# TensorE ordering of weight transposes and value products in the attention phase

A Trainium2 kernel in raw Bass, reviewed for correctness before it was run.

## The reference

~~~python
import jax
import jax.numpy as jnp
from jax import lax
import numpy as np
D_MODEL = 1024
BATCH = 1
SEQ = 1024
DEPTH = 1
CHUNK = 64
D_MIX = D_MODEL
HEAD_DIM = 64
D_A = D_MIX // 2
D_B = D_MIX - D_A
N_HEADS_A = D_A // HEAD_DIM
N_HEADS_B = D_B // HEAD_DIM
N_IDX_HEADS = 16
IDX_DIM = 64
TOPK_MAX = 256
ROPE_THETA = 500000.0
ROT_DIM = HEAD_DIM // 4
IDX_ROT_DIM = IDX_DIM // 4
RET_THETA = 10000.0
Q_BLOCK = 128
N_GROUPS = 4
EXPERTS_PER_GROUP = 8
N_EXPERTS = N_GROUPS * EXPERTS_PER_GROUP
TOP_K_FINE = 2
D_EXPERT = D_MODEL // 2
MOE_BLOCK = 128
EPS = 1e-6
SPLITS = (D_A, D_A, D_A, N_IDX_HEADS * IDX_DIM, IDX_DIM, N_IDX_HEADS, D_B, D_B, D_B, D_B)
D_IN = sum(SPLITS)
kernel_name = 'hybrid_dsa_retention_hmoe_block'
def rmsnorm(x, g):
    xf = x.astype(jnp.float32)
    xf = xf * lax.rsqrt(jnp.mean(xf * xf, axis=-1, keepdims=True) + EPS)
    return xf.astype(x.dtype) * g
def rope(x, pos, rot_dim, theta):
    half = rot_dim // 2
    inv_freq = theta ** (-jnp.arange(half, dtype=jnp.float32) / half)
    ang = pos.astype(jnp.float32)[:, :, None, None] * inv_freq
    cos, sin = jnp.cos(ang), jnp.sin(ang)
    xr = x[..., :rot_dim].astype(jnp.float32)
    x1, x2 = xr[..., :half], xr[..., half:]
    rot = jnp.concatenate([x1 * cos - x2 * sin, x2 * cos + x1 * sin], axis=-1).astype(x.dtype)
    return jnp.concatenate([rot, x[..., rot_dim:]], axis=-1)
def dsa_attention(q, k, v, q_idx, k_idx, w_idx):
    B, S = q.shape[0], q.shape[1]
    k_top = min(TOPK_MAX, S // 4)
    n_blk = S // Q_BLOCK
    key_chunk = jnp.arange(S) // CHUNK
    def to_blocks(t):
        return t.reshape((B, n_blk, Q_BLOCK) + t.shape[2:]).swapaxes(0, 1)
    def block(xs):
        i, qb, qib, wb = xs
        q_chunk = (i * Q_BLOCK + jnp.arange(Q_BLOCK)) // CHUNK
        dots = jnp.einsum('bqhe,bse->bqhs', qib, k_idx, preferred_element_type=jnp.float32)
        score = jnp.einsum('bqh,bqhs->bqs', wb.astype(jnp.float32), jax.nn.relu(dots * IDX_DIM ** -0.5))
        admissible = key_chunk[None, :] <= q_chunk[:, None]
        score = jnp.where(admissible[None], score, -jnp.inf)
        _, sel = lax.top_k(score, k_top)
        k_sel = jax.vmap(lambda kk, ii: kk[ii])(k, sel)
        v_sel = jax.vmap(lambda vv, ii: vv[ii])(v, sel)
        valid = key_chunk[sel] <= q_chunk[None, :, None]
        logits = jnp.einsum('bqhd,bqkhd->bqhk', qb, k_sel, preferred_element_type=jnp.float32) * HEAD_DIM ** -0.5
        logits = jnp.where(valid[:, :, None, :], logits, -1e30)
        p = jax.nn.softmax(logits, axis=-1).astype(v.dtype)
        return jnp.einsum('bqhk,bqkhd->bqhd', p, v_sel)
    out = lax.map(block, (jnp.arange(n_blk), to_blocks(q), to_blocks(q_idx), to_blocks(w_idx)))
    return out.swapaxes(0, 1).reshape(B, S, -1)
def retention(q, k, v, g, pos):
    B, S, H, d = q.shape
    n_c = S // CHUNK
    dt = v.dtype
    log_gamma = jnp.log1p(-jnp.exp2(-5.0 - jnp.arange(H, dtype=jnp.float32)))
    q = rope(q, pos, d, RET_THETA).astype(jnp.float32).reshape(B, n_c, CHUNK, H, d)
    k = (rope(k, pos, d, RET_THETA).astype(jnp.float32) * d ** -0.5).reshape(B, n_c, CHUNK, H, d)
    v = v.astype(jnp.float32).reshape(B, n_c, CHUNK, H, d)
    n = jnp.arange(CHUNK, dtype=jnp.float32)
    diff = n[:, None] - n[None, :]
    decay = jnp.where(diff[None] >= 0, jnp.exp(jnp.maximum(diff, 0.0)[None] * log_gamma[:, None, None]), 0.0)
    scores = jnp.einsum('bcnhd,bcmhd->bchnm', q, k) * decay
    inner = jnp.einsum('bchnm,bcmhe->bcnhe', scores, v)
    zeta = jnp.exp((CHUNK - 1.0 - n)[:, None] * log_gamma[None, :])
    kv = jnp.einsum('bcmhd,bcmhe->bchde', k * zeta[None, None, :, :, None], v)
    g_chunk = jnp.exp(CHUNK * log_gamma)[None, :, None, None]
    def step(state, kv_c):
        return state * g_chunk + kv_c, state
    _, prev = lax.scan(step, jnp.zeros((B, H, d, d), jnp.float32), kv.swapaxes(0, 1))
    prev = prev.swapaxes(0, 1)
    xi = jnp.exp((n + 1.0)[:, None] * log_gamma[None, :])
    cross = jnp.einsum('bcnhd,bchde->bcnhe', q, prev) * xi[None, None, :, :, None]
    y = (inner + cross).reshape(B, S, H, d)
    mu = jnp.mean(y, axis=-1, keepdims=True)
    var = jnp.mean(jnp.square(y - mu), axis=-1, keepdims=True)
    y = (y - mu) * lax.rsqrt(var + EPS)
    return (jax.nn.silu(g.astype(jnp.float32)) * y).astype(dt).reshape(B, S, H * d)
def hybrid_mixer(h, positions, w_in, w_o):
    B, S, _ = h.shape
    proj = jnp.einsum('bsd,de->bse', h, w_in)
    cuts = [int(i) for i in np.cumsum(SPLITS)[:-1]]
    qa, ka, va, qi, ki, wi, qb, kb, vb, gb = jnp.split(proj, cuts, axis=-1)
    qa = rope(qa.reshape(B, S, N_HEADS_A, HEAD_DIM), positions, ROT_DIM, ROPE_THETA)
    ka = rope(ka.reshape(B, S, N_HEADS_A, HEAD_DIM), positions, ROT_DIM, ROPE_THETA)
    va = va.reshape(B, S, N_HEADS_A, HEAD_DIM)
    qi = rope(qi.reshape(B, S, N_IDX_HEADS, IDX_DIM), positions, IDX_ROT_DIM, ROPE_THETA)
    ki = rope(ki.reshape(B, S, 1, IDX_DIM), positions, IDX_ROT_DIM, ROPE_THETA)[:, :, 0]
    wi = wi * N_IDX_HEADS ** -0.5
    y_a = dsa_attention(qa, ka, va, qi, ki, wi)
    shp = (B, S, N_HEADS_B, HEAD_DIM)
    y_b = retention(qb.reshape(shp), kb.reshape(shp), vb.reshape(shp), gb.reshape(shp), positions)
    y = jnp.concatenate([y_a, y_b], axis=-1)
    return jnp.einsum('bse,ed->bsd', y, w_o)
def hier_moe(h, w_router_group, w_router_expert, w_up, w_gate, w_down):
    B, S, D = h.shape
    tok = h.reshape(-1, D)
    N = tok.shape[0]
    pg = jax.nn.softmax(jnp.einsum('nd,dg->ng', tok, w_router_group).astype(jnp.float32), axis=-1)
    grp = jnp.argmax(pg, axis=-1)
    p_grp = jnp.max(pg, axis=-1)
    fine = jnp.einsum('nd,gde->nge', tok, w_router_expert).astype(jnp.float32)
    fine = jnp.take_along_axis(fine, grp[:, None, None], axis=1)[:, 0]
    pe = jax.nn.softmax(fine, axis=-1)
    top_p, top_i = lax.top_k(pe, TOP_K_FINE)
    weights = p_grp[:, None] * top_p / jnp.sum(top_p, axis=-1, keepdims=True)
    experts = grp[:, None] * EXPERTS_PER_GROUP + top_i
    A = N * TOP_K_FINE
    e_flat = experts.reshape(-1)
    w_flat = weights.reshape(-1)
    t_flat = jnp.repeat(jnp.arange(N), TOP_K_FINE)
    order = jnp.argsort(e_flat)
    e_s, t_s, w_s = e_flat[order], t_flat[order], w_flat[order]
    counts = jnp.bincount(e_flat, length=N_EXPERTS)
    starts = jnp.cumsum(counts) - counts
    padded = (counts + MOE_BLOCK - 1) // MOE_BLOCK * MOE_BLOCK
    pends = jnp.cumsum(padded)
    pstarts = pends - padded
    dest = pstarts[e_s] + (jnp.arange(A) - starts[e_s])
    P = A + N_EXPERTS * MOE_BLOCK
    n_blocks = P // MOE_BLOCK
    x_buf = jnp.zeros((P, D), h.dtype).at[dest].set(tok[t_s])
    w_buf = jnp.zeros((P,), jnp.float32).at[dest].set(w_s)
    t_buf = jnp.zeros((P,), jnp.int32).at[dest].set(t_s.astype(jnp.int32))
    blk_expert = jnp.minimum(jnp.searchsorted(pends, jnp.arange(n_blocks) * MOE_BLOCK, side='right'), N_EXPERTS - 1)
    def run(xs):
        xb, e = xs
        return (jax.nn.silu(xb @ w_gate[e]) * (xb @ w_up[e])) @ w_down[e]
    y_buf = lax.map(run, (x_buf.reshape(n_blocks, MOE_BLOCK, D), blk_expert)).reshape(P, D)
    out = jnp.zeros((N, D), h.dtype).at[t_buf].add(y_buf * w_buf[:, None].astype(h.dtype))
    return out.reshape(B, S, D)
def setup_inputs(seed: int = 0) -> dict:
    key = jax.random.key(seed)
    ks = jax.random.split(key, 16)
    nrm = jax.random.normal
    D = D_MODEL
    x = nrm(ks[0], (BATCH, SEQ, D), jnp.float32)
    c = nrm(ks[1], (BATCH, D), jnp.float32)
    offs = jax.random.randint(ks[2], (BATCH, 1), 0, 4096)
    positions = (offs + jnp.arange(SEQ)[None, :]).astype(jnp.int32)
    w_ada = nrm(ks[3], (DEPTH, D, 6 * D), jnp.float32) * (0.5 * D ** -0.5)
    b_ada = 0.01 * nrm(ks[4], (DEPTH, 6 * D), jnp.float32)
    g_norm_mix = 1.0 + 0.01 * nrm(ks[5], (DEPTH, D), jnp.float32)
    w_in = nrm(ks[6], (DEPTH, D, D_IN), jnp.float32) * D ** -0.5
    w_o = nrm(ks[7], (DEPTH, D_MIX, D), jnp.float32) * D_MIX ** -0.5
    g_norm_ffn = 1.0 + 0.01 * nrm(ks[8], (DEPTH, D), jnp.float32)
    w_router_group = nrm(ks[9], (DEPTH, D, N_GROUPS), jnp.float32) * D ** -0.5
    w_router_expert = nrm(ks[10], (DEPTH, N_GROUPS, D, EXPERTS_PER_GROUP), jnp.float32) * D ** -0.5
    w_up = nrm(ks[11], (DEPTH, N_EXPERTS, D, D_EXPERT), jnp.float32) * D ** -0.5
    w_gate = nrm(ks[12], (DEPTH, N_EXPERTS, D, D_EXPERT), jnp.float32) * D ** -0.5
    w_down = nrm(ks[13], (DEPTH, N_EXPERTS, D_EXPERT, D), jnp.float32) * D_EXPERT ** -0.5
    g_norm_final = 1.0 + 0.01 * nrm(ks[14], (D,), jnp.float32)
    return {'x': x, 'c': c, 'positions': positions, 'w_ada': w_ada, 'b_ada': b_ada,
            'g_norm_mix': g_norm_mix, 'w_in': w_in, 'w_o': w_o, 'g_norm_ffn': g_norm_ffn,
            'w_router_group': w_router_group, 'w_router_expert': w_router_expert,
            'w_up': w_up, 'w_gate': w_gate, 'w_down': w_down, 'g_norm_final': g_norm_final}
def reference(x, c, positions, w_ada, b_ada, g_norm_mix, w_in, w_o, g_norm_ffn,
              w_router_group, w_router_expert, w_up, w_gate, w_down, g_norm_final):
    for l in range(DEPTH):
        mod = jnp.einsum('bd,de->be', c, w_ada[l]) + b_ada[l]
        sh1, sc1, gt1, sh2, sc2, gt2 = jnp.split(mod, 6, axis=-1)
        h = rmsnorm(x, g_norm_mix[l]) * (1.0 + sc1[:, None, :]) + sh1[:, None, :]
        x = x + gt1[:, None, :] * hybrid_mixer(h, positions, w_in[l], w_o[l])
        h = rmsnorm(x, g_norm_ffn[l]) * (1.0 + sc2[:, None, :]) + sh2[:, None, :]
        x = x + gt2[:, None, :] * hier_moe(h, w_router_group[l], w_router_expert[l], w_up[l], w_gate[l], w_down[l])
    return rmsnorm(x, g_norm_final)
_drawn_inputs = setup_inputs
def setup_inputs(seed=0):
    import zlib
    import numpy as np
    out = dict(_drawn_inputs(seed))
    spreads = {}
    factors = {'g_norm_mix': 3.696, 'g_norm_ffn': 3.459, 'g_norm_final': 5.791}
    for name, (base, spread) in spreads.items():
        noise = np.random.default_rng([zlib.crc32(name.encode()), seed]).standard_normal(out[name].shape)
        drawn = base * np.exp(spread * noise) if base else spread * noise
        out[name] = jnp.asarray(drawn.astype(out[name].dtype))
    for name, factor in factors.items():
        out[name] = (out[name] * factor).astype(out[name].dtype)
    return out
~~~

## The kernel before

This version passed the check below.

Parts that the change does not touch are left out, as marked.

~~~python
from contextlib import ExitStack
import numpy as np
import concourse.bass as bass
from concourse import mybir
F32 = mybir.dt.float32
F32R = mybir.dt.float32r
I32 = mybir.dt.int32
I8 = mybir.dt.int8
I16 = mybir.dt.int16
BF16 = mybir.dt.bfloat16
ALU = mybir.AluOpType
ACT = mybir.ActivationFunctionType
X_AXIS = mybir.AxisListType.X
P = 128
D = 1024
S = 1024
T = S // P
KD = D // P
HD = 64
HA, HB = 8, 8
NIH = 16
TOPK = 256
DMIX = 512
NG, EPG = 4, 8
NE = NG * EPG
FE = 512
KF = FE // P
EPS = 1e-6
D_IN = 4688
MAX_ITEMS = 2 * S // P + NE
HALF = KD * FE // 2
TBL = MAX_ITEMS + 2
NEG_SCORE = -3.0e38
SPLIT_AT = 4
LAG = 4
COLUMN_BANKS = (0, 6, 2, 7)
STEP_SPEND = 5.0
TAKEN = -3.4e38
NEG_LOGIT = -1.0e30
TILES = (0, 1, 2, 3, 4, 5, 6, 7)
WO_ORDER = (4, 5, 6, 7, 0, 1, 2, 3)
WO_HIGH = {1: (4,), 2: (5,), 3: (6, 7), 4: (0, 1), 5: (2, 3)}
WO_LOW = {2: (4,), 3: (5,), 4: (6, 7), 5: (0, 1), 6: (2, 3)}
SMALLEST = 2.0 ** -126
ROUND = 12582912.0
NO_TOKEN = 4096
TWO_PI = 2.0 * np.pi
PI_HI = 6.28125
PI_MID = float(np.float32(np.round((TWO_PI - PI_HI) * 2**20) / 2**20))
PI_LO = float(np.float32(TWO_PI - PI_HI - PI_MID))
PI_IN = 3.1415925
KEYS_AT, KEYS = 2560, 80
CHUNKS = (("qi0", 1536, 512), ("qi1", 2048, 512), ("qb", 2640, 512), ("kb", 3152, 512),
          ("vb", 3664, 512), ("gb", 4176, 512), ("qa", 0, 512), ("ka", 512, 512), ("va", 1024, 512))
INDEX, RETAIN, ATTEND = 0, 2, 6
FIRST_SCORED = TOPK // P
HALVES = (1, 0)
SCORED = range(FIRST_SCORED, T)
ACC_OFF = {i: sum(P * (j + 1) for j in SCORED if j < i) for i in SCORED}
ACC_ALL = sum(P * (j + 1) for j in SCORED)
SELECT = ((7, 4, 3), (6, 5, 2))
SELECT_STEPS = 32 * len(SELECT)
def constant_table():
# ... lines 64 to 68 left out
    parts["invf"] = np.tile(np.concatenate([inv_a, inv_b])[None], (P, 1))
# ... lines 70 to 76 left out
    parts["unseen"] = np.tile(np.where(p < HD, 1.0, 0.0)[:, None], (1, HD))
    parts["desc"] = np.tile(np.arange(8, 0, -1)[None], (P, 1))
    parts["iota"] = np.tile(np.arange(P)[None], (P, 1))
    parts["even"] = np.tile(2 * np.arange(MAX_ITEMS // 2)[None], (P, 1))
    parts["need"] = np.tile([[511.0 - P * (i + 1) for g in SELECT for i in g]], (P, 1))
    parts["token"] = p[:, None] + P * np.arange(T)[None] - NO_TOKEN
    at, off = {}, 0
    for name, a in parts.items():
        at[name] = (off, off + a.shape[1])
        off += a.shape[1]
    return np.ascontiguousarray(np.concatenate([np.asarray(a, np.float32) for a in parts.values()], 1)), at
CONST, CONST_AT = constant_table()
class Own:
# ... lines 90 to 102 left out
def block_kernel(nc, x, ccol, pos, w_ada, b_cols, b_gt1, b_sc2, b_sh2, b_gt2, g_cols, g_ffn, g_final, w_in, w_o, w_router,
                 w_up, w_gate, w_down, const, out):
    ctx = ExitStack()
    with ctx:
        def sb(name, shape, dt=F32):
            return ctx.enter_context(nc.sbuf_tensor(name, shape, dt))
        def sem(name):
            return ctx.enter_context(nc.semaphore(name))
        def sems(name, n):
            return [sem(f"{name}{i}") for i in range(n)]
        q_dram = nc.dram_tensor("q_dram", (P, 4, S), F32).ap()
        k_dram = nc.dram_tensor("k_dram", (P, 4, S), F32).ap()
        b_dram = nc.dram_tensor("b_dram", (4, S, DMIX), F32).ap()
        yb_dram = nc.dram_tensor("yb_dram", (S, DMIX), F32).ap()
        x1_dram = nc.dram_tensor("x1_dram", (S, D), F32).ap()
        xn_dram = nc.dram_tensor("xn_dram", (S, D), F32).ap()
        late_dram = nc.dram_tensor("late_dram", (4, D), F32).ap()
        y_dram = nc.dram_tensor("y_dram", (MAX_ITEMS * P, D), F32).ap()
        before = ExitStack()
        def sb_before(name, shape):
            return before.enter_context(nc.sbuf_tensor(name, shape, F32))
        rounded = ExitStack()
        BIGR = rounded.enter_context(nc.sbuf_tensor("BIGR", [P, 24576], F32R))[:, :]
        KVR = rounded.enter_context(nc.sbuf_tensor("KVR", [P, 8192 + 2048], F32R))[:, :]
        ACCR = rounded.enter_context(nc.sbuf_tensor("ACCR", [P, ACC_ALL], F32R))[:, :]
        rounded.close()
        rounded = ExitStack()
        rounded.enter_context(nc.sbuf_tensor("BIGP", [P, 24576], F32R))
        WOR = rounded.enter_context(nc.sbuf_tensor("WOR", [P, 4096], F32R))[:, :]
        rounded.close()
        BIG = sb_before("BIG", [P, 24576])
# ... lines 134 to 140 left out
        KV = sb_before("KV", [P, 8192 + 2048])
# ... lines 142 to 146 left out
        ACC = sb_before("ACC", [P, ACC_ALL])
# ... lines 148 to 163 left out
        WKR = rounded.enter_context(nc.sbuf_tensor("WKR", [P, 10000], F32R))[:, :]
        rounded.close()
        WK = sb("WK", [P, 10000])
# ... lines 167 to 184 left out
        L = sb("L", [P, T, 36])
# ... lines 186 to 200 left out
        WA = work([("tmp", (3, 512)), ("s1", (128,)), ("s2", (128,)), ("trq", (2, 512)), ("R", (3, 1024))])
# ... lines 202 to 207 left out
        W = {}
# ... lines 209 to 213 left out
        EV = [WK[:, 2816 + 512 * n:3328 + 512 * n] for n in range(4)]
        SWAPPED = [WK[:, 4864 + 512 * n:5376 + 512 * n] for n in range(2)]
        WB = {name: WK[:, a:a + 512] for name, a in (("y", 4864), ("sq", 5376), ("q", 5888), ("k", 6400), ("v", 6912),
# ... lines 217 to 230 left out
        WC = work([("S", (3, 1024)), ("PT", (2, 512)),
# ... lines 232 to 239 left out
        PT = [WC["PT"][:, 0], WC["PT"][:, 1], KV[:, 5120:5632], KV[:, 5632:6144]]
# ... lines 241 to 245 left out
        WR = work([("e1", (T, NE)), ("e2", (T, NE)), ("A", (T, NE)), ("pre", (T, NE)), ("V", (T, NE)),
# ... lines 247 to 253 left out
        WM = work([("h", (FE,)), ("hs", (FE,)), ("gap", (1192,)), ("Y", (2, D)), ("Xg", (2, D))])
        NF = 4
        WF = {name: [BIG[:, a + D * n:a + D * n + D] for a in places for n in range(T // 2)]
# ... lines 257 to 261 left out
        sw = sb("sw", [P, 2, T])
        srow = sb("srow", [P, 2, T], I32)
        tbl = sb("tbl", [P, TBL], I32)
        gidx = sb("gidx", [P, 2 * NF], I32)
        ssum = sb("ssum", [P, 2, 8])
        nmax = sb("nmax", [P, 4])
        tw = sb("tw", [P, TBL])
        wcol = sb("wcol", [P, 2])
        token_parts = sb("token_parts", [P, 2, T], BF16)
        first_hot = WK[:, 7336:7848].bitcast(BF16).rearrange("p (t n) -> p t n", t=T)
        items = sb("items", [1, 64], I32)
        f_sq, f_ms, f_rs = [[small[:, T * n + t:T * n + t + 1] for t in range(T)] for n in range(3)]
        PS = ctx.enter_context(nc.psum_tensor("PS", [P, 8, 512], F32))
        class Signals:
            def __init__(self):
                self.made = {}
            def __call__(self, name):
                if name not in self.made:
                    self.made[name] = sem(name)
                return self.made[name]
        G = Signals()
        wada_v = w_ada.rearrange("(k p) (a c) -> p a k c", p=P, a=6)
        win_v = w_in.rearrange("(k p) c -> p k c", p=P)
        wo_v = w_o.rearrange("(k p) c -> p k c", p=P)
        x_v = x.rearrange("(t p) d -> t p d", p=P)
        wg_v = w_gate.rearrange("e (p k) f -> e p k f", p=P)
        wu_v = w_up.rearrange("e (p k) f -> e p k f", p=P)
        wd_v = w_down.rearrange("e (p k) f -> e p k f", p=P)
        IN_ORDER = {0: (4, 5, 6, 7, 2, 3), 1: tuple(SCORED)}
        UNIT = [(c, t) for c in range(len(CHUNKS)) for t in IN_ORDER.get(c, range(T))]
        UNITS = len(UNIT)
        FIRST = [[c for c, _ in UNIT].index(c) for c in range(len(CHUNKS))]
        turned = [u for u in range(UNITS) if CHUNKS[UNIT[u][0]][0] not in ("qb", "kb", "vb", "gb", "va")]
        NTURN = len(turned)
        TURN1 = FIRST[RETAIN]
        copied = [u for u in range(UNITS) if not FIRST[RETAIN] <= u < FIRST[ATTEND]]
        NCOPY = len(copied)
        def evacuated(u):
            c, t = UNIT[u]
            if u in copied:
                return G("a_copied"), copied.index(u) + 1
            if c < RETAIN + 2:
                return G("b_split"), u - FIRST[RETAIN] + 1
            return G("b_copied"), u - FIRST[RETAIN] - 2 * T + 1
        def bank_of(u):
            return u % 2 if u >= FIRST[ATTEND] else u % 4
        def bank_before(u):
            if u < 4 or FIRST[RETAIN] <= u < FIRST[RETAIN] + 4:
                return None
            return u - 2 if u >= FIRST[ATTEND] + 2 else u - 4
        def turn_bank(m):
            return (4 if m < TURN1 else 2) + m % 2
        LATE = (("gt1", 2), ("sc2", 4), ("sh2", 3), ("gt2", 5))
        LATE_STEPS = 2 * KD
        NU = len(SCORED) * NIH
        def late_after(n):
            most = (2 * n + 1) * NIH * ACC_ALL // (2 * LATE_STEPS)
            return next(u for u in range(NU) if sum(P * (FIRST_SCORED + v // NIH + 1) for v in range(u + 1)) >= most)
        LATE_AFTER = {late_after(n): n for n in range(LATE_STEPS)}
        assert len(LATE_AFTER) == LATE_STEPS
        def cols_of(i):
            return P * (i + 1)
        def tile(t):
            return slice(P * t, P * (t + 1))
        order = []
        def mix(i):
            return [("mix", (i, 0)), ("mix", (i, 1))]
        between = {i: [[("route", i - 2), ("mix", (i - 1, 0))], [("mix", (i - 1, 1))], [("norm", i - 1)],
                       [("turn", i - 1)]] for i in range(3, T)}
        between[0] = [[], [], [], []]
        between[1] = [[], [], [("mix", (0, 0))], [("mix", (0, 1))]]
        between[2] = [[("turn", 0), ("mix", (1, 0))], [("route", 0), ("mix", (1, 1))], [("norm", 1)], [("turn", 1)]]
        between[T] = [[("route", T - 2), ("choose", 0), ("mix", (T - 1, 0))], [("choose", 1), ("mix", (T - 1, 1)), ("rank", 0)],
                      [("norm", T - 1), ("turn", T - 1)], [("route", T - 1)]]
        for i in range(T + 1):
            for k in range(4):
                if i < T:
                    order.append(("heads", (i, 2 * k, 2 * k + 2)))
                order += between[i][k]
            if i < T:
                order.append(("rows", i))
            if i == 1:
                order.append(("norm", 0))
        uses7 = []
        for kind, n in order:
            if kind == "rows":
                uses7.append(("rows", n, 0))
            if kind == "mix":
                uses7.append(("mix", n[0], n[1]))
            if kind == "route":
                uses7.append(("route", n, 0))
        at7 = {use: n for n, use in enumerate(uses7)}
        def groups(i):
            return (TILES[i] + 4) // 4
        def pt_index(i, h, g):
            return HA * sum(groups(k) for k in range(i)) + (h // 2) * 2 * groups(i) + 2 * g + h % 2
        def pv_index(i, h, g):
            return pt_index(i, h, g) // 2
        TAIL = 2
        GATE, DOWN, UP = (0, 1), (2, 3), (4, 5)
        def place(i, s, q):
            if s == TAIL:
                return 6 * i + (q - 4), q
            if isinstance(i, int) and i == 0:
                return (q, q) if q in GATE else (q - 2, q - 2)
            return 6 * i + (q - 2), (2 + 6 * s + q) % 4
        def known(i, below):
            return isinstance(i, int) and i < below
        PEELED = 3
        MOST_ROUNDS = (MAX_ITEMS - PEELED - 1) // 2
        def steps(engine, rounds, step):
            for i in range(PEELED):
                step(i, i % 2, False)
            rounds = rounds()
            with engine.Fori(0, rounds) as j:
                step(2 * j + PEELED, 1, False)
                step(2 * j + PEELED + 1, 0, False)
            step(2 * rounds + PEELED, 1, True)
            return rounds
        def count(rounds):
            return 2 * rounds + PEELED + 1
        block = ctx.enter_context(nc.Block())
        @block.sync
        def _(sp):
            early = CONST_AT["invf"][1]
            for dst, src in ((cst[:, 0:early], const[:, 0:early]), (cc[:, :], ccol), (bc[:, :, :], b_cols),
                             (gc[:, :], g_cols), (posi[:, :], pos)):
                sp.dma_start(dst, src).then_inc(G("ld_const"), 16)
            for t in range(T):
                sp.dma_start(xall[:, t, :], x_v[t]).then_inc(G(f"ld_x{t}"), 16)
            def load_weights(n):
                _, c0, w = CHUNKS[n]
                sp.dma_start(W[n][0], win_v[:, :, c0:c0 + w]).then_inc(G(f"ld_w{n % 3}"), 16)
            for k in range(KD):
                sp.dma_start(ada_both[:, :, k], wada_v[:, 0:2, k]).then_inc(G(f"slot{k // 2}"), 16)
            _, c0, w = CHUNKS[0]
            sp.dma_start(W[0][0][:, 0:4], win_v[:, 0:4, c0:c0 + w]).then_inc(G("ld_w0"), 16)
            sp.dma_start(W[0][0][:, 4:8], win_v[:, 4:8, c0:c0 + w]).then_inc(G("ld_first"), 16)
            sp.dma_start(w_keys, win_v[:, :, KEYS_AT:KEYS_AT + KEYS]).then_inc(G("ld_k0"), 16)
            sp.dma_start(cst[:, early:], const[:, early:]).then_inc(G("ld_rest"), 16)
            sp.wait_ge(G("xt_ready"), T)
            load_weights(1)
            sp.wait_ge(G("a_proj"), FIRST[RETAIN])
            load_weights(2)
            sp.wait_ge(G("sc_ready"), NU)
            load_weights(3)
            def load_rows(name, n, t):
                sp.dma_start(WB[name], b_dram[n, tile(t), :]).then_inc(G("ld_bqk" if name in "qk" else f"ld_b{name}"), 16)
            def rows_of_group(group):
                for a in range(4):
                    yield slice(32 * a, 32 * a + 32), LATE[2 * group + a // 2][0], slice(512 * (a % 2), 512 * (a % 2) + 512)
            sp.wait_ge(G("late_used"), LATE_STEPS)
            for group in range(2):
                for rows, row, part in rows_of_group(group):
                    sp.dma_start(late_bias[group][rows], {"gt1": b_gt1, "sc2": b_sc2, "sh2": b_sh2, "gt2": b_gt2}[row][0:32, part])\
                        .then_inc(G("ld_const"), 16)
            for n in range(RETAIN, ATTEND):
                if n > RETAIN:
                    sp.wait_ge(G("a_proj"), FIRST[n])
                    load_weights(n + 1)
                if n == RETAIN + 1:
# ... lines 423 to 572 left out
        def _(pool):
# ... lines 574 to 603 left out
            own(tt(WC["sc2"], WC["sc2"], WC["g"], ALU.mult), G("pool_set"))
            for kind, n in order:
                if kind == "norm":
                    pool.wait_ge(G("norm_ms"), T + n + 2)
                    own(tt(small[:, 49:50], small[:, 48:49], expo[:, 0:1], ALU.pow), G("norm_rs"))
# ... lines 609 to 662 left out
        def _(act):
            own = Own(act, G("act_step"))
            A = nc.scalar.activation
# ... lines 666 to 733 left out
            for u in range(NU):
                K = cols_of(FIRST_SCORED + u // NIH)
# ... lines 736 to 787 left out
            def exponent(u):
                i, h = divmod(u, HA)
                S_ = WC["S"][:, u % 3, 0:cols_of(TILES[i])]
# ... lines 791 to 805 left out
            for kind, i in order:
                if kind == "choose" and i == 1:
                    choice_exponents(0)
                if kind == "heads":
                    i, lo, hi = i
                    K = cols_of(TILES[i])
                    u = HA * i + lo
                    if u == 0:
                        exponent(0)
                        exponent(1)
                    for g in range(groups(i)):
                        for h in range(lo, hi):
                            n = pt_index(i, h, g)
                            w = min(512, K - 512 * g)
# ... lines 820 to 823 left out
                    for v in (u + 2, u + 3):
                        if v < HA * T:
                            exponent(v)
                    for k in WO_HIGH.get(4 * i + lo // 2, ()):
                        act.wait_ge(G("ld_w0" if k >= 4 else "ld_w1"), 64)
                        own.go(A(wo_hi[k], wo[:, k], ACT.Copy), G("w_hi"))
                if kind == "rows":
                    act.wait_ge(G("c_ytr"), i + 1)
                    if i >= 1:
# ... lines 833 to 836 left out
                    own.go(A(yhi[:, 0:4], WC["yT"][:, 0:4], ACT.Copy), G("c_yhi"))
                if kind == "norm":
                    act.wait_ge(G("c_x1"), i + 1)
                    if i >= 1:
# ... lines 841 to 843 left out
                    if i == T - 1:
                        for q in GATE:
                            high(0, 0, q)
                if kind == "turn":
                    act.wait_ge(G("c_htr"), i + 1)
                    if i >= 1:
# ... lines 850 to 915 left out
        def _(dve):
            own = Own(dve, G("dve_step"))
            V = nc.vector
# ... lines 919 to 985 left out
            def split_low(n, part=None):
                raw_, lo, hi = W[n]
                for k in range(0, KD, 2) if part is None else (2 * part,):
                    dve.wait_ge(G("w_hi"), 4 * n + k // 2 + 1)
                    own.go(V.tensor_tensor(lo[:, k:k + 2], raw_[:, k:k + 2], hi[:, k:k + 2].bitcast(F32), ALU.subtract),
                           G("w_lo"))
            def hidden_low(at, ks):
# ... lines 993 to 1035 left out
            for u in range(NU):
                i, h = FIRST_SCORED + u // NIH, u % NIH
                K = cols_of(i)
                acc = ACC[:, ACC_OFF[i]:ACC_OFF[i] + K]
                R = WA["R"][:, u % 3, 0:K]
# ... lines 1041 to 1077 left out
            def select():
# ... lines 1079 to 1089 left out
                for i, col in columns:
                    K = cols_of(i)
# ... lines 1092 to 1100 left out
                for i, col in columns:
                    K = cols_of(i)
# ... lines 1103 to 1125 left out
            def negated_logits(u):
                i = u // HA
                n = TILES[i]
                K = cols_of(n)
# ... lines 1130 to 1132 left out
                if u >= 3:
                    pi, ph = divmod(u - 3, HA)
                    dve.wait_ge(G("c_tr"), pt_index(pi, ph, groups(pi) - 1) + 1)
                own.go(V.tensor_tensor_reduce(
                    out=WC["S"][:, u % 3, 0:K], in0=PS[:, b:b + 2, :].rearrange("p b c -> p (b c)")[:, 0:K],
# ... lines 1138 to 1243 left out
            def choose(a, b):
# ... lines 1245 to 1248 left out
                desc = c("desc")
                def largest(values, k, top, first, scratch):
                    own(V.tensor_reduce(top, values, X_AXIS, ALU.max))
                    own(V.tensor_tensor(scratch, values, top.unsqueeze(2).to_broadcast([P, n, k]), ALU.is_equal))
                    own(V.tensor_tensor(scratch, scratch, desc[:, 8 - k:8].unsqueeze(1).to_broadcast([P, n, k]),
                                        ALU.mult))
# ... lines 1255 to 1278 left out
            def low(i, s, q):
                n, slot = place(i, s, q)
                dve.wait_ge(G("m_hi"), n + 1)
                V.tensor_tensor(wlo[:, slot], first_gate[q] if known(i, 1) and q in GATE else raw[:, q],
                                whi[:, slot].bitcast(F32), ALU.subtract)\
                    .then_inc(G("m_lo"), 1)
            for kind, i in order:
                if kind == "choose":
                    if i == 0:
                        own(V.memset(WR["pre"][:, 0], 0.0))
# ... lines 1289 to 1291 left out
                    spend(1.0, first_choice)
                if kind == "heads":
                    i, lo, hi = i
                    for u in range(HA * i + lo + 2, min(HA * i + hi + 2, HA * T)):
                        negated_logits(u)
                    quarter = 4 * i + lo // 2
                    if quarter < 3:
                        next(finish, None)
                    for k in WO_LOW.get(quarter, ()):
                        dve.wait_ge(G("w_hi"), 4 * (ATTEND + 3) + WO_ORDER.index(k) + 1)
                        own.go(V.tensor_tensor(wo_lo[:, k], wo[:, k], wo_hi[k].bitcast(F32), ALU.subtract), G("w_lo"))
                if kind == "rows":
                    dve.wait_ge(G("c_exp"), HA * (i + 1))
                    own(V.reciprocal(ssum[:, i % 2, :], ssum[:, i % 2, :]), G("c_over"))
                    if i >= 1:
                        dve.wait_ge(G("b7_ready"), at7[("mix", i - 1, 1)] + 1)
                    dve.wait_ge(G("b7_ready"), at7[("rows", i, 0)] + 1)
                    dve.wait_ge(G("c_pv"), pv_index(i, HA - 2, groups(i) - 1) + 1)
                    own(V.tensor_copy(WC["yT"][:, 0:4], PS[:, 7, :].rearrange("p (j n) -> p j n", j=4)), G("b7_free"))
                    own(V.tensor_tensor(WC["yT"][:, 0:4], PS[:, 6, :].rearrange("p (j n) -> p j n", j=4),
# ... lines 1312 to 1316 left out
                    own.go(V.tensor_tensor(ylo[:, 0:4], WC["yT"][:, 0:4], yhi[:, 0:4].bitcast(F32), ALU.subtract),
                           G("c_ylo"))
                if kind == "mix":
                    i, h = i
                    if h == 0:
# ... lines 1322 to 1331 left out
                    own(V.tensor_tensor(WC["x"][:, part], WC["x"][:, part], WC["sq"][:, part], ALU.add),
                        G("c_x1") if h else None)
                if kind == "norm":
                    if i == 0:
                        dve.wait_ge(G("pool_set"), 3 + 1)
# ... lines 1337 to 1345 left out
                    if i == T - 1:
                        for q in GATE:
                            low(0, 0, q)
                if kind == "route":
                    dve.wait_ge(G("b7_ready"), at7[("route", i, 0)] + 1)
                    own(V.tensor_copy(L[:, TILES[i], :], PS[:, 7, 0:36]), G("b7_free"))
# ... lines 1352 to 1489 left out
        def _(pe):
# ... lines 1491 to 1598 left out
            for u in range(NU):
                i, h = FIRST_SCORED + u // NIH, u % NIH
                K = cols_of(i)
# ... lines 1602 to 1614 left out
            def query_keys(i, lo):
                K = cols_of(TILES[i])
                if lo == 0:
                    if i == 0:
                        pe.wait_ge(G("ld_k0"), 32)
                    pe.wait_ge(G(f"ld_q{i % 2}"), 16 * (i // 2 + 1))
                if HA * i + lo >= 2:
                    pe.wait_ge(G("c_soft"), HA * i + lo)
                for b in range((K + 511) // 512):
                    w = min(512, K - 512 * b)
                    for h in (lo, lo + 1):
                        rows = slice(HD * (h % 2), HD * (h % 2) + HD)
                        last = mm(PS[:, 2 * (h % 2) + b, 0:w], queries(i)[rows, h // 2, :],
                                  kaT[rows, h // 2, 512 * b:512 * b + w], start=True, stop=True)
                        if w < 512 or 512 * b + w == K:
                            last.then_inc(G("c_qk"), 1)
            def retain_turn(t):
                pe.wait_ge(G("ld_bqk"), 32 * (t + 1))
                if t >= 1:
                    pe.wait_ge(G("b_yread"), t)
                for j in range(4):
                    last = tr(PS[:, 4, P * j:P * j + P], WB["q"][:, P * j:P * j + P], ident)
                last.then_inc(G("b_trq"), 1)
                if t >= 1:
                    pe.wait_ge(G("b_state"), t)
                for j in range(4):
                    last = tr(PS[:, 5, P * j:P * j + P], WB["k"][:, P * j:P * j + P], ident)
                last.then_inc(G("b_trk"), 1)
            def retain_scores(t):
                pe.wait_ge(G("b_qbd"), t + 1)
                pe.wait_ge(G("b_kT"), t + 1)
                if t == 0:
                    pe.wait_ge(G("late_rows"), 3)
                else:
                    pe.wait_ge(G("b_sm"), t)
                for h in range(HB):
                    rows = slice(HD * (h % 2), HD * (h % 2) + HD)
                    last = mm(PS[:, 6 + h % 2, P * (h // 2):P * (h // 2) + P], WB["kT"][rows, h // 2, :],
                              WB["qT"][rows, h // 2, :], start=True, stop=True)
                last.then_inc(G("b_s"), 1)
                pe.wait_ge(G("ld_bv"), 16 * (t + 1))
                if t < T - 1:
                    for j in range(4):
                        last = mm(PS[:, 5, P * j:P * j + P], WB["k"][:, P * j:P * j + P], WB["v"][:, P * j:P * j + P],
                                  start=True, stop=True)
                    last.then_inc(G("b_kv"), 1)
            def retain_values(t):
                pe.wait_ge(G("b_sm"), t + 1)
                for h in range(HB):
                    if t >= 1 and h % 2 == 0:
                        mm(PS[:, 4, HD * h:HD * h + 2 * HD], WB["qT"][:, h // 2, :], WB["st"][:, h // 2, :],
                           start=True, stop=False)
                    last = mm(PS[:, 4, HD * h:HD * h + HD], WB["S"][:, h, :], WB["v"][:, HD * h:HD * h + HD],
                              start=(t == 0), stop=(t == 0 or h % 2 == 1))
                last.then_inc(G("b_y"), 1)
            for step in range(3 * T):
                t, part = divmod(step, 3)
                project(FIRST[ATTEND] + step)
                if 1 <= step <= 2 * T:
                    a_turn(TURN1 + step - 1)
                (retain_turn, retain_scores, retain_values)[part](t)
            pe.wait_ge(G("a_copied"), NCOPY)
            pe.wait_ge(G("a_evac"), NTURN)
            query_keys(0, 0)
            for name in ("b_yread", "b_sm"):
                pe.wait_ge(G(name), T)
            pe.wait_ge(G("b_state"), T - 1)
            def bank7(use):
                if at7[use] >= 1:
                    pe.wait_ge(G("b7_free"), at7[use])
            def turn_weights(i, h, g):
                n = pt_index(i, h, g)
                if g == 0:
                    pe.wait_ge(G("c_exp"), HA * i + h + 1)
                if n >= 2:
                    pe.wait_ge(G("c_pt"), n - 1)
                for b in range(4 * g, min(4 * g + 4, TILES[i] + 1)):
                    last = tr(PS[:, 4 + n % 2, P * (b % 4):P * (b % 4) + P],
                              WC["S"][:, (HA * i + h) % 3, P * b:P * b + P], ident)
                last.then_inc(G("c_tr"), 1)
            def values(i, lo, g):
                n = pt_index(i, lo, g)
                pe.wait_ge(G("c_pt"), n + 2)
                if lo == 0 and g == 0 and i >= 1:
                    pe.wait_ge(G("c_y"), i)
                for b in range(4 * g, min(4 * g + 4, TILES[i] + 1)):
                    for h in (lo, lo + 1):
                        rows = slice(HD * (h % 2), HD * (h % 2) + HD)
                        last = mm(PS[rows, 6, P * (h // 2):P * (h // 2) + P], va[:, b, HD * h:HD * h + HD],
                                  PT[(n + h % 2) % 4][:, P * (b % 4):P * (b % 4) + P], start=(b == 0), stop=(b == TILES[i]))
                last.then_inc(G("c_pv"), 1)
            def rank_tokens(a, b):
                rank = PS[:, 0, NE * a:NE * b]
                mm(rank, c("before"), WR["A"][:, a:b].rearrange("p t e -> p (t e)"), start=True, stop=False)
                return mm(rank, ones[:, :], WR["pre"][:, a:b].rearrange("p t e -> p (t e)"), start=False, stop=True)
            for kind, i in order:
                if kind == "rank":
                    pe.wait_ge(G("r_dve"), 1)
                    rank_tokens(0, T - 1)
                if kind == "heads":
                    i, lo, hi = i
                    if i == 0 and lo == 0:
                        n_rows = n_turns = 0
                    if lo + 2 < HA:
                        query_keys(i, lo + 2)
                    elif i + 1 < T:
                        query_keys(i + 1, 0)
                    if n_rows:
                        pe.wait_ge(G("c_yT"), n_rows)
                    if n_turns:
                        pe.wait_ge(G("c_h2"), n_turns)
                    for g in range(groups(i)):
                        for h in range(lo, hi):
                            turn_weights(i, h, g)
                        if g >= 1:
                            values(i, lo, g - 1)
                    values(i, lo, groups(i) - 1)
                if kind == "rows":
                    pe.wait_ge(G("c_over"), i + 1)
                    bank7(("rows", i, 0))
                    for h in range(HA):
                        rows = slice(HD * (h % 2), HD * (h % 2) + HD)
                        last = mm(PS[rows, 7, P * (h // 2):P * (h // 2) + P],
                                  ssum[:, i % 2, h:h + 1].to_broadcast([P, HD]), ident, start=True, stop=True)
                    last.then_inc(G("b7_ready"), 1)
                    pe.wait_ge(G("ld_yb"), 16 * (i + 1))
                    if n_turns:
                        pe.wait_ge(G("c_h2"), n_turns)
                    for k in range(4):
                        last = tr(PS[:, 4, P * k:P * k + P], WC["yb"][:, P * k:P * k + P], ident)
                    last.then_inc(G("c_ytr"), 1)
                    n_rows = i + 1
                if kind == "mix":
                    i, h = i
                    if h == 0:
                        pe.wait_ge(G("c_ylo"), i + 1)
                        pe.wait_ge(G("c_yT"), i + 1)
                    bank7(("mix", i, h))
                    part = slice(512 * h, 512 * h + 512)
                    for n, k in enumerate(WO_ORDER):
                        if i == 0 and h == 0:
                            pe.wait_ge(G("w_lo"), 4 * (ATTEND + 3) + n + 1)
                        last = split_product(PS[:, 7, :], yhi[:, k, :], ylo[:, k, :], wo_hi[k][:, part], wo_lo[:, k, part],
                                             n == 0, n == KD - 1)
                    last.then_inc(G("b7_ready"), 1)
                if kind == "turn":
                    pe.wait_ge(G("c_xn"), i + 1)
                    if i < T - 1:
                        turn_rows(WC["sq"], 4).then_inc(G("c_htr"), 1)
                    else:
                        for h in range(2):
                            pe.wait_ge(G("c_xn"), T + h)
                            for k in range(4 * h, 4 * h + 4):
                                last = tr(PS[:, 4 + h, P * (k % 4):P * (k % 4) + P], WC["sq"][:, P * k:P * k + P], ident)
                            last.then_inc(G("c_htr"), 1)
                    n_turns = i + 1
                if kind == "route":
                    pe.wait_ge(G("c_h2"), i + 1)
                    bank7(("route", i, 0))
                    pe.wait_ge(G("ld_c"), 16 * 4)
                    for k in range(KD):
                        if i == T - 1 and k == 4:
                            pe.wait_ge(G("c_h2"), T + 1)
                        last = mm(PS[:, 7, 0:36], WC["h2T"][:, k, :], WC["wr"][:, 36 * k:36 * k + 36],
                                  start=(k == 0), stop=(k == KD - 1))
                    last.then_inc(G("b7_ready"), 1)
            def turn(i, s):
                pe.wait_ge(G(f"ld_rows{s}"), 8 * (i - s) + 16)
                if not known(i, 1):
                    pe.wait_ge(G("m_xlo"), i)
                spread = WM["Xg"][:, s].rearrange("p (n k) -> p k n", k=KD)
                for k in range(KD):
                    last = tr(PS[:, k // 4, P * (k % 4):P * (k % 4) + P], spread[:, k], ident)
                last.then_inc(G("m_xtr"), 1)
            pe.wait_ge(G("r_dve"), 2)
            rank_tokens(T - 1, T).then_inc(G("r_pe"), 1)
            mm(PS[:, 1, 0:NE], ones[:, :], WR["cnt"], start=True, stop=True).then_inc(G("r_pe"), 1)
            pe.wait_ge(G("r_oh"), 1)
            for t in range(T):
                for part in range(2):
                    last = mm(PS[:, 7, 0:1], first_hot[:, t], token_parts[:, part, t:t + 1], start=(t == 0 and part == 0),
                              stop=(t == T - 1 and part == 1))
            last.then_inc(G("r_acc"), 1)
            pe.wait_ge(G("r_dve"), 3)
            mm(PS[0:1, 3, 0:P], WR["col"], ident, start=True, stop=True).then_inc(G("r_pe"), 1)
            pe.wait_ge(G("r_items"), 1)
            turn(0, 0)
            def row_tables():
                for n in range(2 * T):
                    if n % T == 0:
                        pe.wait_ge(G("r_oh"), n // T + 2)
                    last = mm(PS[:, 6, 0:2 * TBL], WR["ohp"][:, n], WR["ohi"][:, n].rearrange("p a n -> p (a n)"),
                              start=(n == 0), stop=(n == 2 * T - 1))
                last.then_inc(G("r_acc"), 1)
            def load_rounds():
                pe.wait_ge(G("r_items"), 2)
                return nc.tensor.value_load(items[0:1, 63:64], min_val=1, max_val=MOST_ROUNDS)
# ... lines 1812 to 1862 left out
_OUT = "out_dram"
def kernel(**inputs):
# ... lines 1865 to 1894 left out
    for name, v in arrays.items():
        v = np.ascontiguousarray(v)
        given[f"in_{name}"] = v
        args[name] = nc.dram_tensor(f"in_{name}", v.shape, mybir.dt.from_np(v.dtype), kind="ExternalInput").ap()
    args["out"] = nc.dram_tensor(_OUT, (S, D), F32, kind="ExternalOutput").ap()
# ... lines 1900 to 1903 left out
~~~

## The change

The change runs the value products of the sparse attention one group behind the weight transposes, across head pairs as well as within one. TensorE transposes the next pair's weights first and only then multiplies the previous group. It therefore need not idle while ScalarE copies a freshly transposed group from PSUM into `PT`. A new `flush` entry at the end of each query tile issues the last pending product before `rows` reads the sums.

~~~diff
--- before.py
+++ after.py
@@ -338,8 +338,9 @@
                 if i < T:
                     order.append(("heads", (i, 2 * k, 2 * k + 2)))
                 order += between[i][k]
             if i < T:
+                order.append(("flush", i))
                 order.append(("rows", i))
             if i == 1:
                 order.append(("norm", 0))
         uses7 = []
@@ -1706,9 +1707,13 @@
             def rank_tokens(a, b):
                 rank = PS[:, 0, NE * a:NE * b]
                 mm(rank, c("before"), WR["A"][:, a:b].rearrange("p t e -> p (t e)"), start=True, stop=False)
                 return mm(rank, ones[:, :], WR["pre"][:, a:b].rearrange("p t e -> p (t e)"), start=False, stop=True)
+            behind = None
             for kind, i in order:
+                if kind == "flush":
+                    values(*behind)
+                    behind = None
                 if kind == "rank":
                     pe.wait_ge(G("r_dve"), 1)
                     rank_tokens(0, T - 1)
                 if kind == "heads":
@@ -1725,11 +1730,11 @@
                         pe.wait_ge(G("c_h2"), n_turns)
                     for g in range(groups(i)):
                         for h in range(lo, hi):
                             turn_weights(i, h, g)
-                        if g >= 1:
-                            values(i, lo, g - 1)
-                    values(i, lo, groups(i) - 1)
+                        if behind:
+                            values(*behind)
+                        behind = i, lo, g
                 if kind == "rows":
                     pe.wait_ge(G("c_over"), i + 1)
                     bank7(("rows", i, 0))
                     for h in range(HA):
~~~

## The check

The check is the build for the chip, then a run in the instruction-level simulator with its race detector on. The run must end, and the outputs must be finite and agree with the reference within bounds. The ways it can end:

A. it passes
B. a data race: two accesses to the same memory (SBUF, PSUM or DRAM) that nothing orders, a PSUM bank conflict among them
C. a semaphore race: a wait that different increments can meet, or an increment or clear that is not ordered with a wait and can change what the wait sees
D. deadlock or hang: instructions wait on each other for ever, whether the build finds the cycle, the simulator stops, or the run times out
E. NaN or inf turns up in an output or on the way
F. wrong values: finite, but they differ from the reference by more than the check allows
G. a read of memory that was never written or still holds another tile's data, or an access out of bounds
H. the build refuses the kernel: no space, an operand or instruction that the hardware rules do not allow, or a check of the builder such as low-precision accumulation
I. the chip stops the program with an error

## The review, before the run

**Order and count of `c_pv`.** `values` calls still come in the order (tile, pair, group), each once, and `flush` empties `behind` before `rows`. `pv_index` therefore still names the right count. DVE's `rows` wait for `pv_index(i, HA - 2, groups(i) - 1) + 1` is met by the flush. Safe.

**`PT` reuse.** There are four buffers. At most groups n, n+1 (just transposed) and n-2, n-1 (pending) are live. The old code already had this depth inside a pair when `groups(i)` is 2. The ACT wait is among the lines left out, but a wait on the product of n-4 fits both versions. Safe as far as shown.

**Deadlock.** The product of n-4 is issued before the transposes of n, so ACT's copy n never needs a product that sits behind a later TensorE wait. `mix(0,0)` needs `c_ylo` and `c_yT` of tile 0, which follow flush 0. No cycle found.

**Bank 6.** `values` keeps its wait `c_y >= i` at the first group of a tile. The delay only moves it later. Safe.

**Bank 7, banks 0 to 3.** `mix`, `route` and `rows` go through `bank7(...)`, and `query_keys` waits on `c_soft`. Neither relied on `values`. `rank` writes bank 0 after the last flush. Safe.

**The `flush` entry on other engines.** The visible loops test `kind ==`, so they skip it. `uses7` ignores it too.

**Banks 4 and 5.** This is the place that deserves the least trust. Three kinds of work in the loop over `order` write them:
- `turn_weights` writes `PS[:, 4 + n % 2, ...]`, which ACT copies to `PT`, raising `c_pt`.
- `rows` writes `PS[:, 4, ...]`.
- `turn` calls `turn_rows(WC["sq"], 4)`. Eight 128-column transposes need two banks, and the last-tile branch names them as `PS[:, 4 + h, ...]`.

After `turn` or `rows`, the next head pair is guarded by `c_h2` and `c_yT`. In the other direction, from weights to `turn`, the only order was the wait inside the trailing `values(i, lo, groups(i) - 1)`: `pe.wait_ge(G("c_pt"), n + 2)`. That call now runs after the `turn`.

First case: `between[2][0]` puts `turn 0` straight after `heads (2,0,2)`.
- `pt_index(2,0,0)` is 8·(1+1) = 16, and head 1 gives 17. They fill banks 4 and 5 with 384 columns each.
- The transposes wait only for `c_pt >= 15` and `c_pt >= 16`, so copies 16 and 17 are not covered.
- `behind` is None after flush 1, so no product runs here.
- `turn` then waits only for `c_xn >= 1` and overwrites both banks.
- The wait `c_pt >= 18` now comes in `heads (2,2,4)`, after that write.

`c_xn` does not help. It belongs to `norm 0`, which stands after `rows 1` and before `heads (2,0,2)` in the `order` that TensorE, ScalarE and DVE follow. ACT's copies 16 and 17 come later in its own stream, so no producer of `c_xn` implies them.

The same holds in steady state. In tile 4, `heads (4,6,8)` ends with n = 46 and 47. The product issued there waits for `c_pt >= 46`, and `turn 3` follows. `norm 3` stands before that pair. Turns 0 to 6 are all exposed; only turn 7, after the final flush, is covered.

So a TensorE write and a ScalarE read of the same PSUM bytes are unordered. The Trainium skill's "PSUM — Partial Sum Buffer" says that such a meeting in one bank and quadrant is an error the hardware does not arbitrate. Late timing would instead put normalised rows into `PT`. The race detector should report it before any output is compared.

`rows` writes bank 4 too, but the flush directly before it waits for the last `c_pt`. Safe.

**Numerics and shapes.** Operands, start/stop flags and accumulation order are unchanged, and no group of another kind opens bank 6 between delayed products.

The remaining doubt is the unseen body of `turn_rows`, which would need a `c_pt` wait of its own.

Chances: A 7, B 86, C 1, D 2, E 0.5, F 2, G 0.5, H 0.5, I 0.5.

Forecast: B

## The result

The version failed with a data race.

~~~text
PsumBankConflict: PSUM bank conflict (core 0): PE WRITE(PS) and the earlier Activation READ(PS) both use PSUM bank 4, partitions 0-31, and nothing orders them: the earlier instruction is Activation instruction #488 and engine PE is only synchronized with Activation instructions through #487. Two engines may not access one 2048-byte PSUM bank within the same 32-partition quadrant at the same time, reads included and whether or not their bytes overlap (here partitions 0-127 on Activation and 0-127 on PE): the bank is one single-ported RAM per partition and the hardware does not arbitrate. On trn2 the NEFF runs to completion and NRT reports TRAINIUM_NC_ERROR_TYPE_PSUM_COLLISION (NRT_EXEC_COMPLETED_WITH_ERR, code 1004), a colliding read can return corrupted data and a colliding Activation or DVE write is mostly dropped; measured for every pairing of a PE write, an Activation read or write and a DVE read or write in one block, clean across quadrants and across banks. Order the two with a semaphore wait, or put them on different banks. (neuron-cc's scheduler fences such pairs, in a pass concourse does not run; Tile serializes the accesses to each PSUM bank.)
Prior Instruction I-2329 : ACT Activation wait:S[c_pv]>=7 out=[dt.float32@WK_set+3072:[[10000, 128], [1, 384]]] in=[dt.float32@PS_set+2048:[[4096, 128], [1, 384]], 0, 1, 0] func=ActivationFunctionType.Copy  update:S[c_pt]++1
Current Instruction I-8811 :  PE Matmult wait:S[c_xn]>=1 out=[dt.float32@PS_set+2048:[[4096, 128], [1, 128]]] in=[dt.float32@cst_set:[[1190, 128], [1, 128]], dt.float32@WK_set+6656:[[10000, 128], [1, 128]]] start_tensor_calc=True stop_tensor_calc=True is_transpose=True tile_size=(128, 128) tile_position=(0, 0) 
~~~

## The repair

A later version passed the same check. Against the failing version:

~~~diff
--- before.py
+++ after.py
@@ -331,21 +331,22 @@
         between[0] = [[], [], [], []]
         between[1] = [[], [], [("mix", (0, 0))], [("mix", (0, 1))]]
         between[2] = [[("turn", 0), ("mix", (1, 0))], [("route", 0), ("mix", (1, 1))], [("norm", 1)], [("turn", 1)]]
         between[T] = [[("route", T - 2), ("choose", 0), ("mix", (T - 1, 0))], [("choose", 1), ("mix", (T - 1, 1)), ("rank", 0)],
                       [("norm", T - 1), ("turn", T - 1)], [("route", T - 1)]]
         for i in range(T + 1):
             for k in range(4):
                 if i < T:
                     order.append(("heads", (i, 2 * k, 2 * k + 2)))
+                if i < T and k == 3:
+                    order.append(("flush", i))
                 order += between[i][k]
             if i < T:
-                order.append(("flush", i))
                 order.append(("rows", i))
             if i == 1:
                 order.append(("norm", 0))
         uses7 = []
         for kind, n in order:
             if kind == "rows":
                 uses7.append(("rows", n, 0))
             if kind == "mix":
                 uses7.append(("mix", n[0], n[1]))
@@ -1707,18 +1708,20 @@
             def rank_tokens(a, b):
                 rank = PS[:, 0, NE * a:NE * b]
                 mm(rank, c("before"), WR["A"][:, a:b].rearrange("p t e -> p (t e)"), start=True, stop=False)
                 return mm(rank, ones[:, :], WR["pre"][:, a:b].rearrange("p t e -> p (t e)"), start=False, stop=True)
             behind = None
             for kind, i in order:
                 if kind == "flush":
                     values(*behind)
                     behind = None
+                if kind == "turn" and i < T - 1:
+                    pe.wait_ge(G("c_pt"), n_weights)
                 if kind == "rank":
                     pe.wait_ge(G("r_dve"), 1)
                     rank_tokens(0, T - 1)
                 if kind == "heads":
                     i, lo, hi = i
                     if i == 0 and lo == 0:
                         n_rows = n_turns = 0
                     if lo + 2 < HA:
                         query_keys(i, lo + 2)
@@ -1728,18 +1731,19 @@
                         pe.wait_ge(G("c_yT"), n_rows)
                     if n_turns:
                         pe.wait_ge(G("c_h2"), n_turns)
                     for g in range(groups(i)):
                         for h in range(lo, hi):
                             turn_weights(i, h, g)
                         if behind:
                             values(*behind)
                         behind = i, lo, g
+                    n_weights = pt_index(i, hi - 1, groups(i) - 1) + 1
                 if kind == "rows":
                     pe.wait_ge(G("c_over"), i + 1)
                     bank7(("rows", i, 0))
                     for h in range(HA):
                         rows = slice(HD * (h % 2), HD * (h % 2) + HD)
                         last = mm(PS[rows, 7, P * (h // 2):P * (h // 2) + P],
                                   ssum[:, i % 2, h:h + 1].to_broadcast([P, HD]), ident, start=True, stop=True)
                     last.then_inc(G("b7_ready"), 1)
                     pe.wait_ge(G("ld_yb"), 16 * (i + 1))
~~~

## Which parts matter

Each of these was run through the same check:

- only the part of the repair at lines 340 to 342 (from `order += between[i][k]`) of the failing version: failed with a data race, as before
- only the part of the repair at lines 1737 to 1737 (from `if kind == "rows":`) of the failing version: failed with a data race, as before
- the repair without its part at lines 340 to 342 (from `order += between[i][k]`) of the failing version: passed the check
- the repair without its part at lines 1716 to 1716 (from `if kind == "rank":`) of the failing version: failed with a data race, as before

## Why

**The fault.** Before the change, every head pair ended with `values(i, lo, groups(i) - 1)`. That call begins with `pe.wait_ge(G("c_pt"), n + 2)`, a wait for ScalarE to have copied both of the pair's last transposed groups out of PSUM. It ordered two things at once. The product could not read `PT` too early, and whatever TensorE issued next could not write banks 4 and 5 while ScalarE was still reading them.

The change replaces that call with `if behind: values(*behind)` and `behind = i, lo, g`. The product, and the wait inside it, move past whatever `order` places after the pair. For pairs followed by `turn`, that includes a write of the same banks by `turn_rows(WC["sq"], 4)`.

**How the message comes about.** The first `turn` in `order` is `("turn", 0)` in `between[2][0]`, directly after `heads (2, 0, 2)`.
- `groups(0)`, `groups(1)` and `groups(2)` are all 1, so `pt_index(2,0,0)` is 8·(1+1) = 16, and head 1 has 17.
- Transpose 16 goes to bank 4 + 16 % 2 = 4. It has `cols_of(2)` = 384 columns.
- The two transposes wait for `c_pt` 15 and 16, so neither covers copy 16.
- `behind` is `None` after the flush of tile 1, so no product runs here.
- `turn` waits only for `c_xn`.

The message shows the same things. The ScalarE copy reads `PS_set+2048`, which is 4·512 and so bank 4, over 384 columns. It writes `WK_set+3072`, where `PT[0]` would sit after the 3072 elements of `S`, and 16 % 4 is 0. Its wait `S[c_pv]>=7` fits a wait for the product of groups 12 and 13, index 6. The TensorE transpose waits on `S[c_xn]>=1` and writes `PS_set+2048`. TensorE is synchronised with ScalarE through #487, and the copy is #488.

**The repair.** The cure is `pe.wait_ge(G("c_pt"), n_weights)` before every `turn` but the last. `n_weights` is set after each pair to `pt_index(i, hi - 1, groups(i) - 1) + 1`. For turn 0 that is 17 + 1 = 18, the same value the old product waited for. It is a real order: ScalarE raises `c_pt` on the copies themselves, so both reads have finished before the transposes start.

The runs of parts agree. Without the wait at 1716 the race remains, although both other parts are present. The assignment at 1737 only supplies the number, and alone it still fails. The repair without that assignment was not run.

Moving `flush` ahead of `between[i][3]` is not needed. Alone it fails, and the repair passes without it. By the code it would order turns 1 to 6, since turn n follows the last pair of tile n + 1 and the flush carries the `c_pt` wait. It cannot help turn 0, which follows the first pair of tile 2. That division was not run turn by turn.

**Not settled.** The check stopped at turn 0. That turns 1 to 6 raced as well in the failing version follows from the code, not from a run. For instance, turn 3 follows groups 46 and 47, while the product issued before it waits only for `c_pt >= 46`. The bodies of `turn_rows` and of the ScalarE copy are left out above; the message shows their waits for this one pair only.

## On a chip

Yes, harm is possible on a chip. The Trainium skill's page "PSUM — Partial Sum Buffer" says a TensorE write and a ScalarE read meeting in one bank and quadrant raise a collision error (status 1004) and mostly give the reader wrong data. By the code, a `turn` that lands before the copy would also put normalised rows into `PT`; whether the two meet in time on silicon was not run.

## The review in hindsight

The review named the fault, the banks, the first trip and the letter. The deciding step was to ask what else the moved call had ordered: "the only order was the wait inside the trailing `values(i, lo, groups(i) - 1)`". It also listed the attention phase's visible writers of banks 4 and 5 and walked `order` to the first `turn`, where it counted 16 and 17 against the waits 15 and 16. The message shows that trip: bank 4, 384 columns, `c_xn` at 1.

It closed the `c_xn` escape by the place of `norm 0`, and it cleared `rows` because the flush stands directly before it. Both agree with the repair, which passes with a `c_pt` wait added at `turn` alone.

It left one doubt open, an own `c_pt` wait in the unseen `turn_rows`. The message closes it for turn 0: TensorE is synchronised with ScalarE only through #487, so no wait before the transpose covers copy #488. Its claim that turns 0 to 6 are all exposed is sound by the code, but the run shows only turn 0. No real flaw is visible.

## What to carry to other kernels

When a call is moved later for overlap, list every wait inside it and ask which later instructions relied on that wait, not only which data the call itself reads. For each PSUM bank the moved wait protected, find every other writer in the same engine's order and check that it still waits for the last reader. A wait for a writer's own input, such as `c_xn` here, does not by itself show that its output bank has been read.
